# Two mixer layers with a gated feed-forward and final RMS norm

A Trainium2 kernel in Tile, and a series of changes to it. Each change is traced through the code, then its result is given.

The kernel streams weight chunks through `wpool`, splits each into a high and a low float32r part on ScalarE and VectorE, and multiplies into the six `ps_acc` banks. `feat_super` leaves features on the partitions and `tok_super` leaves tokens there, and each hands its finished accumulators to an evacuation function. Side work such as `fox`, `hgrn` and `rwkv` is written as generators in `queue`, which `pump` advances between chunks and which take the two `ps_mix` banks. Semaphores, slots and bank order are generated from the order in which the code accesses the tiles. At the end `ev_part` and `ev_out` add the output products to the residual, `finish_rows` applies the final norm, and DMAs store the rows to `out`.

## The kernel

This version passes the check below. Parts that the changes do not touch are left out, as marked.

~~~python
import math
from contextlib import ExitStack
import concourse.bass as bass
import concourse.tile as tile
from concourse import mybir
from concourse._compat import with_exitstack
from concourse.masks import make_identity
F32 = mybir.dt.float32
F32R = mybir.dt.float32r
U8 = mybir.dt.uint8
AF = mybir.ActivationFunctionType
ALU = mybir.AluOpType
AX = mybir.AxisListType
P = 128
D = 2048
S = 256
NM = 16
L = S + NM
KT = D // P
DFF = 5632
NH = 8
RMS_EPS = 1e-6
LNX_EPS = 64e-5
NEG = -1.0e30
WCH = 1024
EMH = math.exp(-0.5)
RATE2 = 1.2
def bc(ap, n):
    return ap.unsqueeze(len(ap.shape)).to_broadcast(list(ap.shape) + [n])
def bc_mid(ap, n):
    s = list(ap.shape)
    return ap.unsqueeze(1).to_broadcast([s[0], n] + s[1:])
# ... lines 33 to 41 left out
):
    nc = tc.nc
    pe, act, dve, pool = nc.tensor, nc.scalar, nc.vector, nc.gpsimd
    PSUM = bass.MemoryType.PSUM
    const = ctx.enter_context(tc.tile_pool(name="const", bufs=1))
    wpool = ctx.enter_context(tc.tile_pool(name="wpool", bufs=4))
    apool = ctx.enter_context(tc.tile_pool(name="apool", bufs=1))
    ps_acc = ctx.enter_context(tc.tile_pool(name="ps_acc", bufs=6, space=PSUM))
    ps_mix = ctx.enter_context(tc.tile_pool(name="ps_mix", bufs=2, space=PSUM))
    dram = ctx.enter_context(tc.tile_pool(name="dram", bufs=1, space=bass.MemoryType.DRAM))
    def acc_bank():
        b = ps_acc.tile([P, 512], F32, name="acc")
        return b
    def mix_bank():
        b = ps_mix.tile([P, 512], F32, name="mx")
        return b
    queue = []
    credit = [0.0]
    def step():
        while queue:
            try:
                return next(queue[0]) or 1.0
            except StopIteration:
                queue.pop(0)
        return 0.0
    def pump(n):
        credit[0] = min(credit[0] + n, n)
        with ExitStack() as es:
            if behind[0] is not None:
                for ins in splits[-1 - behind[0]]:
                    es.enter_context(tc.issue_after(ins.ins))
            while queue and credit[0] > 0.0:
                credit[0] -= step()
    def drain():
        while queue:
            step()
    rate = [0]
    behind = [None]
    mm_last = [None]
    def split(hi, lo, src):
        return (
            act.copy(hi, src),
            dve.tensor_tensor(lo, src, hi.bitcast(F32), ALU.subtract),
        )
    AHEAD = 3
    plan = []
    loaded = []
    ready = []
    splits = []
    hold = []
    spare = []
    pos = [0, 0]
    def plan_super(w2, c0, ncol, kts, ch=2):
        for k in range(0, len(kts), ch):
            plan.append((w2, kts[k], min(ch, len(kts) - k), c0, ncol))
    def plan_cols(w2, c0, ncol, kts, width=512, ch=2):
        for c in range(c0, c0 + ncol, width):
            plan_super(w2, c, min(width, c0 + ncol - c), kts, ch)
    def load_chunk():
        w2, k0, nk, c0, ncol = plan[pos[0]]
        pos[0] += 1
        st = wpool.tile([P, WCH], F32, name="st", bufs=3)
        n = nk * ncol
        nc.sync.dma_start(
            st[:, :n].rearrange("p (k n) -> p k n", n=ncol),
            w2[k0 * P:(k0 + nk) * P, c0:c0 + ncol].rearrange("(k p) n -> p k n", p=P),
        )
        loaded.append((st[:, :n], ncol))
    def issue_chunk():
        if not loaded:
            load_chunk()
        st, ncol = loaded.pop(0)
        if spare:
            t = T(spare.pop(0), F32R)
            wh, wl = (t[:, i * WCH:i * WCH + st.shape[1]] for i in range(2))
        else:
            wh, wl = (wpool.tile([P, WCH], F32R, name=name)[:, :st.shape[1]] for name in ("wh", "wl"))
        with ExitStack() as es:
            while hold:
                es.enter_context(tc.issue_after(hold.pop().ins))
            splits.append(split(wh, wl, st))
        ready.append(tuple(w.rearrange("p (k n) -> p k n", n=ncol) for w in (wh, wl)))
    def next_chunk(k0, c0, ncol):
        _, pk, nk, pc, pn = plan[pos[1]]
        assert (pk, pc, pn) == (k0, c0, ncol), (plan[pos[1]], k0, c0, ncol)
        pos[1] += 1
        while len(splits) < min(len(plan), pos[1] + AHEAD):
            issue_chunk()
        return nk, ready.pop(0)
    def feat_super(c0, ncol, nkt, hilo, n, evac):
        groups = [(m, min(P, ncol - m)) for m in range(0, ncol, P)]
        accs = [acc_bank() for _ in groups]
        k0 = 0
        while k0 < nkt:
            nk, (wh, wl) = next_chunk(k0, c0, ncol)
            ops = [hilo(k0 + k) for k in range(nk)]
            for i, ((m, mw), a) in enumerate(zip(groups, accs)):
# ... lines 139 to 153 left out
                if k0 + nk == nkt:
                    evac(i, av)
            k0 += nk
            pump(rate[0])
    def total(dst, ps):
        act.copy(dst, ps[:, 1, :])
        return dve.tensor_tensor(dst, ps[:, 0, :], dst, ALU.add)
    def scaled(dst, ps, row):
        total(dst, ps)
        dve.tensor_tensor(dst, dst, row, ALU.mult)
    def tok_super(c0, kts, hilo, evac, ncol=512, head=0, tail=0, hook=None):
        width = min(ncol, 512)
        ch = 1024 // ncol if ncol > 512 else 2
        keys = [(tb, h) for tb in range(2) for h in range(ncol // width)]
        accs = {key: acc_bank()[:, :width] for key in keys}
        nkt = len(kts)
        n = -(-nkt // ch)
        got = {}
        def run(key, ci):
            tb, h = key
            if ci not in got:
                got[ci] = next_chunk(kts[ci * ch], c0, ncol)
            nk, (wh, wl) = got[ci]
            a = accs[key]
            for k in range(nk):
                j = ci * ch + k
                hi, lo = (hilo(kts[j], tb)[:, i, tb * P:(tb + 1) * P] for i in range(2))
                wk, wm = (w[:, k, h * width:(h + 1) * width] for w in (wh, wl))
                pe.matmul(a, hi, wk, start=j == 0, stop=False)
                pe.matmul(a, lo, wk, start=False, stop=False)
                mm_last[0] = pe.matmul(a, hi, wm, start=False, stop=j == nkt - 1)
        for key in keys:
            for ci in range(head):
                run(key, ci)
                if hook:
                    hook("head", key, ci)
        for ci in range(head, n - tail):
            for key in keys:
                run(key, ci)
            pump(rate[0])
        for key in keys:
            for ci in range(n - tail, n):
                run(key, ci)
                if hook:
                    hook("tail", key, ci - n + tail)
            evac(key[0], accs[key], key[1])
    FC = 344
    OUT1_KT = list(range(8, 12)) + list(range(4)) + list(range(12, KT))
    OUT2_KT = list(range(4, 8))
    ALL_KT = list(range(KT))
    plan_cols(w_in[0], 5120, 1024, ALL_KT)
# ... lines 205 to 213 left out
    for c in range(0, DFF, 512):
        plan_super(w_ffn_in[0], c, 512, ALL_KT)
        plan_super(w_ffn_in[0], DFF + c, 512, ALL_KT)
    plan_cols(w_ffn_down[0], 0, D, list(range(DFF // P)), 1024, 1)
    plan_super(w_in2[0], 1024, 512, ALL_KT)
    plan_super(w_in2[0], 4096, P, ALL_KT, 8)
    for c in (0, 2048, 3072, 3584, 4224 + 1024, 4224 + 2048, 4224 + 3072, 4224,
              1536, 512, 2560, 4736 + 1024, 4736 + 2048, 4736 + 3072, 4736):
        plan_super(w_in2[0], c, 512, ALL_KT)
    plan_cols(w_out[0], 0, D, OUT1_KT)
    plan_cols(w_out[0], 0, D, OUT2_KT)
    ident = const.tile([P, P], F32)
    make_identity(nc, ident)
    ones = const.tile([P, P], F32)
    dve.memset(ones, 1.0)
    eps_t = const.tile([P, 2], F32)
# ... lines 230 to 232 left out
    kpool = ctx.enter_context(tc.tile_pool(name="kpool", bufs=1, side="right"))
    mixers = ExitStack()
    cb1 = mixers.enter_context(tc.tile_pool(name="cb1", bufs=1, side="right"))
    tpool = mixers.enter_context(tc.tile_pool(name="tpool", bufs=1, side="right"))
    def T(i, dt=F32):
        t = tpool.tile([P, 2048], dt, name=f"t{i}")
        return t
    def T8(i, dt=F32):
        return T(i, dt).rearrange("p (k t) -> p k t", t=S)
    def T4(i):
        return T(i, F32R).rearrange("p (k a t) -> p k a t", a=2, t=S)
    scr_stack = ExitStack()
    scr = scr_stack.enter_context(tc.tile_pool(name="scr", bufs=2, side="right"))
    x2d = x[0]
    prow = scr.tile([P, 2, P], F32, name="prow", tag="qe1", bufs=1)
    pcol = const.tile([P, 2, P], F32)
    pool.memset(prow, 0.0)
    rows = {}
    fill = [0, 0]
    def add_rows(key, ap, g):
        n = ap.shape[0]
        nc.gpsimd.dma_start(prow[fill[g]:fill[g] + n, g, :], ap)
        rows[key] = (g, fill[g])
        fill[g] += n
    def r128(ap):
        return ap.rearrange("(n p) -> n p", p=P)
    def pv(key, i, n=1):
        g, o = rows[key]
        return pcol[:, g, o + i:o + i + n]
    def param_cols(g):
        b = mix_bank()
        pe.transpose(b[:, :P], prow[:, g, :], ident)
        dve.tensor_copy(pcol[:, g, :], b[:, :P])
    xt = [T(i) for i in (6, 7)]
    def load_x(c0, n):
        for tb in range(2):
            cs = slice(c0, c0 + n)
            nc.sync.dma_start(xt[tb][:, cs], x2d[tb * P:(tb + 1) * P, cs])
    pre_row = scr.tile([16, P], F32, name="pre_row", tag="qe0", bufs=1)
# ... lines 272 to 283 left out
    pre_col = cb1.tile([P, 16], F32)
# ... lines 285 to 287 left out
    def operand(n=S):
        t = apool.tile([P, KT, 2, n], F32R, name="opnd")
        return t
    def split_pair(t, src):
        return split(t[:, :, 0, :], t[:, :, 1, :], src)
    ah = operand()
    def x_pair(kp):
# ... lines 295 to 302 left out
        h = scr.tile([P, 2, S], F32, name="hq", tag="lg")
# ... lines 304 to 310 left out
    def h_ops0(k):
        while x_pairs[0] < min(KT // 2, k // 2 + 3):
            x_pair(x_pairs[0])
            x_pairs[0] += 1
        return h_ops(k)
    def h_ops(k):
        return ah[:, k]
    def h_tok(k, tb):
        return ah[:, k]
    ssq = cb1.tile([P, 2], F32)
    rst = cb1.tile([P, 2], F32)
    rr1 = cb1.tile([P, S], F32, name="rr1")
    dg = cb1.tile([P, S], F32)
    dg_last = [None]
    def inv_norm(dst, src):
        q = act.activation(dst, src, AF.Sqrt, scale=1.0 / D, bias=eps_r)
        dve.reciprocal(dst, dst)
        return q
    def spread(r2):
        dg_last[0] = dve.tensor_tensor(
            dg.rearrange("p (b t) -> p b t", t=P), bc_mid(ident, 2), bc(r2, P), ALU.mult
        )
        b = mix_bank()
        pe.matmul(b[:, :S], ones, dg, start=True, stop=True)
        return b[:, :S]
    def token_sums(b, parts):
        for tb in range(2):
            for i, t in enumerate(parts):
                pe.matmul(
                    b[:, tb:tb + 1], t[:, tb * P:(tb + 1) * P], ones[:, 0:1],
                    start=i == 0, stop=i == len(parts) - 1,
                )
    def row_scales():
        xsq = T(2)
        for tb in range(2):
            act.activation(xsq, xt[tb], AF.Square, accum_out=ssq[:, tb:tb + 1])
            yield
        inv_norm(rst, ssq)
        for _ in range(2):
            yield
        act.copy(rr1, spread(rst))
# ... lines 352 to 355 left out
    bfox = cb1.tile([P, NH], F32)
# ... lines 357 to 365 left out
    cmask = cb1.tile([P, P], F32)
# ... lines 367 to 371 left out
    up_f = const.tile([P, P], F32)
# ... lines 373 to 377 left out
    LEVELS = [16, 8, 4, 2, 1]
    lmask = cb1.tile([P, len(LEVELS), P], U8)
    def block_upper(lev):
        nb = P // lev
        bd = scr.tile([P, P], F32, name="bd", tag="z")
# ... lines 383 to 394 left out
    def level_masks():
        prev = block_upper(32)
        for li, lev in enumerate(LEVELS):
            bd = block_upper(lev)
            mt = scr.tile([P, P], F32, name="mt", tag="pt")
# ... lines 400 to 409 left out
    e127 = cb1.tile([P, P], F32)
    pool.memset(e127, 0.0)
    pool.memset(e127[:, P - 1:P], 1.0)
    lbt = cb1.tile([P, 5, NH], F32)
    omu = const.tile([P, 33], F32)
    oka = const.tile([P, 8], F32)
# ... lines 416 to 430 left out
    queue.append(params())
    def feat_section(c0, evac):
        for s in range(2):
            feat_super(c0 + 512 * s, 512, KT, h_ops0, S, lambda i, ps, s=s: evac(4 * s + i, ps))
# ... lines 435 to 439 left out
    fz = cb1.tile([P, 5, 2, NH], F32)
    def ev_bv(s, tb, ps):
        n = min(FC, 1024 - FC * s)
        act.activation(bv[:, tb, FC * s:FC * s + n], ps[:, :n], AF.Copy, scale=rst[:, tb:tb + 1])
        if n < FC:
            act.activation(fz[:, 0, tb, :], ps[:, n:], AF.Copy, scale=rst[:, tb:tb + 1])
# ... lines 446 to 452 left out
    def pipeline(stages, n):
        for t in range(n + len(stages) - 1):
            for i in reversed(range(len(stages))):
                if 0 <= t - i < n:
                    stages[i](t - i)
                    yield
    exp_last = [None]
    def fox():
# ... lines 461 to 470 left out
        fc = scr.tile([NH, 2, S], F32, name="fc", tag="qe0", bufs=1)
        dve.memset(fc[:, 0, :], 1.0)
        dve.tensor_tensor_scan(fc[:, 1, :], fc[:, 0, :], b[:NH, :S], 0.0, ALU.mult, ALU.add)
        fc_dram = dram.tile([NH, S], F32, name="fc_dram")
# ... lines 475 to 479 left out
        def scores(hd):
            b = banks[hd] = mix_bank()
            pe.matmul(b[:, 0:P], bq[:, hd, 0:P], bk[:, hd, 0:P], start=True, stop=True)
            pe.matmul(b[:, P:3 * P], bq[:, hd, P:S], bk[:, hd, :], start=True, stop=True)
        def maxima(hd):
            b = banks.pop(hd)
            lg = lgs[hd] = scr.tile([P, 3 * P], F32, name="lg", tag="lg")
# ... lines 487 to 490 left out
            st8 = sts[hd] = scr.tile([P, 8], F32, name="st8")
# ... lines 492 to 498 left out
        def normalise(hd):
            lg, st8 = lgs[hd], sts.pop(hd)
            dve.reciprocal(st8[:, 6:8], st8[:, 4:6])
            dve.tensor_scalar(lg[:, 0:P], lg[:, 0:P], st8[:, 6:7], None, ALU.mult)
            dve.tensor_scalar(lg[:, P:], lg[:, P:], st8[:, 7:8], None, ALU.mult)
        def turn(hd):
            lg = lgs.pop(hd)
            b = mix_bank()
            for j in range(3):
                pe.transpose(b[:, j * P:(j + 1) * P], lg[:, j * P:(j + 1) * P], ident)
            pt = pts[hd] = scr.tile([P, 3 * P], F32, name="pt", tag="pt")
            act.copy(pt, b[:, :3 * P])
        def values(hd):
            pt = pts.pop(hd)
            b = mix_bank()
            pe.matmul(b[:, :S], bv[:, 0, hd * P:(hd + 1) * P], pt[:, 0:S], start=True, stop=False)
            pe.matmul(b[:, P:S], bv[:, 1, hd * P:(hd + 1) * P], pt[:, S:], start=False, stop=True)
            act.copy(ob[:, hd, :], b[:, :S])
# ... lines 517 to 520 left out
    def ev_af(j, ps):
        sgn = scr.tile([P, S], F32, name="sgn", tag="pt")
        z = scr.tile([P, S], F32, name="z")
        scaled(z, ps, rr1)
        act.activation(ka[:, j, :], z, AF.Sigmoid, scale=-1.0)
        act.activation(sgn, z, AF.Sigmoid)
        pool.tensor_scalar(ka[:, j, :], ka[:, j, :], lbt[:, 4, j:j + 1], None, ALU.mult)
        pool.tensor_scalar(ba[:, j, :], sgn, lbt[:, 4, j:j + 1], lbt[:, 3, j:j + 1], ALU.mult, ALU.add)
    feat_section(1024, ev_af)
    def log_decay():
        for j in range(0, NH, 2):
            with tc.issue_after(exp_last[0].ins):
                act.activation(ba[:, j:j + 2, :], ba[:, j:j + 2, :], AF.Ln)
            yield
            for i in range(4):
                sl = ba[:, j + i // 2, (i % 2) * P:(i % 2 + 1) * P]
                dve.tensor_tensor_scan(sl, ones, sl, 0.0, ALU.mult, ALU.add)
# ... lines 538 to 543 left out
    def hgrn():
        qes = [scr.tile([P, 4, S], F32, name=f"qe{i}", bufs=1) for i in range(2)]
        kes = [scr.tile([P, 4, S], F32, name=f"ke{i}", bufs=1) for i in range(2)]
# ... lines 547 to 552 left out
        for g in range(2):
            hs = slice(4 * g, 4 * g + 4)
            bsc = None
            for lev in [128, 64, 32] + LEVELS:
                qe, ke = qes[par], kes[par]
                par ^= 1
                def v(t):
                    return t.rearrange("p h (n m) -> p (h n) m", m=2 * lev)
# ... lines 561 to 601 left out
                for tb in range(2):
                    ts = slice(tb * P, (tb + 1) * P)
                    b = mix_bank()
                    b4 = b.rearrange("p (h n) -> p h n", n=P)
                    def asking(t):
                        return t.rearrange("p (n m) -> p n m", m=2 * lev)[:, :, lev - 1:]
                    for h in range(4):
                        for i in range(0, P, 64):
                            ks = slice(tb * P + i, tb * P + i + 64)
                            pe.matmul(
                                asking(b4[i:i + 64, h, i:i + 64]), ke[:, h, ks], asking(qe[:, h, ks]),
                                start=True, stop=True,
                            )
                    def all_asking(t):
                        return t.rearrange("p h (n m) -> p h n m", m=2 * lev)[:, :, :, lev - 1:]
                    for i in range(0, P, 64):
                        r = slice(i, i + 64)
                        dve.copy_predicated(
                            all_asking(scs[r, tb, :, r]), bc_mid(asking(lmask[r, li, r]), 4), all_asking(b4[r, :, r])
                        )
                yield
            dk = scr.tile([P, 2, 4], F32, name="dk")
# ... lines 624 to 626 left out
            b = mix_bank()
            pe.matmul(b[:, :8], e127, dk.rearrange("p b h -> p (b h)"), start=True, stop=True)
            dve.tensor_tensor(
                scs[:, :, :, P - 1], scs[:, :, :, P - 1], b[:, :8].rearrange("p (b h) -> p b h", h=4), ALU.add
            )
            yield
            for tb in range(2):
# ... lines 634 to 641 left out
                st8 = scr.tile([P, 12], F32, name="hst")
                on = scr.tile([P, 4, P], F32, name="on", tag="lg")
# ... lines 644 to 666 left out
    def ev_ag(j, ps):
        z = scr.tile([P, S], F32, name="z")
        scaled(z, ps, rr1)
        act.activation(ga_s[:, j, :], z, AF.Sigmoid)
        pool.tensor_tensor(ga_s[:, j, :], ga_s[:, j, :], z, ALU.mult)
    feat_section(3072, ev_ag)
    def cols(s, n=512):
        return slice(n * s, n * s + n)
    gb_t = [T(0), T(1)]
# ... lines 676 to 694 left out
    def ev_ga(s, tb, ps):
        with tc.issue_after(hgrn_last[0].ins):
            act.activation(ga_t[tb][:, cols(s)], ps, AF.Sigmoid, scale=rst[:, tb:tb + 1])
# ... lines 698 to 700 left out
    def pre_a():
        for q in range(4):
            ks = slice(2 * q, 2 * q + 2)
            split_pair(up["a"][q // 2][:, 2 * (q % 2):2 * (q % 2) + 2], oa[:, ks, :])
            yield
    def up_ops(key):
        return lambda k, tb: up[key][k // 4][:, k % 4]
    up_a = operand()
    up["a"] = [up_a[:, 0:4], up_a[:, 4:8]]
    queue.append(pre_a())
    def ev_ub(s, tb, ps):
        g = gb_t[tb][:, cols(s)]
        dve.tensor_tensor(g, g, ps, ALU.mult)
# ... lines 714 to 717 left out
    scr = scr_stack.enter_context(tc.tile_pool(name="scr2", bufs=2, side="right"))
# ... lines 719 to 722 left out
    def row_of(vec):
        t = T(10)
        nc.gpsimd.dma_start(t, vec.partition_broadcast(P))
        return t
    wrow = row_of(norm_mix_post[0])
    def turn4(src):
        b = mix_bank()
        for i in range(4):
            pe.transpose(b[:, i * P:(i + 1) * P], src[:, i * P:(i + 1) * P], ident)
        return b.rearrange("p (k t) -> p k t", t=P)
    def tok(tb, c0=0):
        return slice(c0 + tb * P, c0 + tb * P + P)
    def ev_merge(s, tb, ps):
        t = ga_t[tb][:, cols(s)]
        dve.tensor_tensor(t, t, ps, ALU.mult)
        pool.tensor_tensor(t, t, gb_t[tb][:, cols(s)], ALU.add)
        queue.append(turn_merged(s, tb))
    def turn_merged(s, tb):
        b = turn4(ga_t[tb][:, cols(s)])
        split(mg[s][:, :, 0, tok(tb)], mg[s][:, :, 1, tok(tb)], b)
        yield
    for s in range(4):
        tok_super(512 * s, ALL_KT[:8], up_ops("a"), lambda tb, ps, h, s=s: ev_merge(s, tb, ps))
    def norm_join(yw, wrow, gkey, opnd, col0, sxx_in, sxx_out):
        sy = cb1.tile([P, 2, 6], F32, name="sy")
        sq = cb1.tile([P, 2, 8], F32, name="sq")
        rt = cb1.tile([P, 2], F32, name="rt")
        def ev(tb, i, ps):
            j = scr.tile([P, 512], F32, name="junk", bufs=2)
            q = act.activation(j, ps, AF.Square, accum_out=sy[:, tb, i:i + 1])
            if i == 0 and tb == 0:
                with tc.issue_after(q.ins):
                    act.preload_act_table(AF.Sqrt)
            if i == 3:
                act.activation(rt[:, tb:tb + 1], sy[:, tb, 3:4], AF.Sqrt, scale=1.0 / D, bias=sy[:, tb, 5:6])
                y = dve.tensor_tensor(yw(tb, 3), ps, wrow[:, cols(3)], ALU.mult)
                r = dve.reciprocal(rt[:, tb:tb + 1], rt[:, tb:tb + 1])
                return r
            dve.tensor_tensor(yw(tb, i), ps, wrow[:, cols(i)], ALU.mult)
            products(tb, i)
            if i == 2:
                dve.tensor_reduce(sy[:, tb, 4:5], sy[:, tb, 0:3], AX.X, ALU.add)
                dve.tensor_scalar(sy[:, tb, 5:6], sy[:, tb, 4:5], 1.0 / D, RMS_EPS, ALU.mult, ALU.add)
        def products(tb, i):
            j = scr.tile([P, 512], F32, name="junk", bufs=2)
            act.activation(j, yw(tb, i), AF.Square, accum_out=sq[:, tb, i:i + 1])
            j = scr.tile([P, 512], F32, name="junk2", bufs=1)
            dve.scalar_tensor_tensor(
                j, yw(tb, i), 1.0, xr[tb][:, cols(i)], ALU.mult, ALU.mult, accum_out=sq[:, tb, 4 + i:5 + i]
            )
        joined = [0, 0]
        turned = [0, 0]
        def join(tb):
            c = joined[tb]
            joined[tb] += 1
            if c == 3:
                products(tb, 3)
            x_ = xr[tb][:, cols(c)]
            return dve.scalar_tensor_tensor(x_, yw(tb, c), rt[:, tb:tb + 1], x_, ALU.mult, ALU.add)
        def turn(tb):
            c = turned[tb]
            turned[tb] += 1
            if joined[tb] <= c:
                join(tb)
            b = turn4(xr[tb][:, cols(c)])
            for i in range(4):
                k = 4 * c + i
                hi, lo = (opnd[:, k, a, tok(tb, col0)] for a in range(2))
                act.activation(hi, b[:, i, :], AF.Copy, scale=pv(gkey, k))
                dve.scalar_tensor_tensor(lo, b[:, i, :], pv(gkey, k), hi.bitcast(F32), ALU.mult, ALU.subtract)
        def need(k, tb, ahead=2):
            while turned[tb] <= min(3, (k + ahead) // 4):
                turn(tb)
        def sums():
            while min(turned) < 4:
                yield
            tot = scr.tile([P, 2, 2], F32, name="tot", bufs=1)
            dve.tensor_reduce(tot[:, 0, :], sq[:, :, 0:4], AX.X, ALU.add)
            dve.tensor_reduce(tot[:, 1, :], sq[:, :, 4:8], AX.X, ALU.add)
            dve.tensor_tensor(sxx_out, rt, tot[:, 0, :], ALU.mult)
            dve.scalar_tensor_tensor(sxx_out, tot[:, 1, :], 2.0, sxx_out, ALU.mult, ALU.add)
            dve.tensor_tensor(sxx_out, sxx_out, rt, ALU.mult)
            dve.tensor_tensor(sxx_out, sxx_out, sxx_in, ALU.add)
        return ev, join, turn, need, sums
    ssq1 = cb1.tile([P, 2], F32)
    ssq2 = cb1.tile([P, 2], F32)
    rst2 = cb1.tile([P, 2], F32)
    rst3 = cb1.tile([P, 2], F32)
# ... lines 811 to 815 left out
    def ev_o(s, tb, ps):
        ev(tb, s, ps)
        if s == 3:
            for _ in range(2):
                join(tb)
    def early(what, key, ci):
        if what == "tail" and key[0] == 1 and ci == 1:
            turn(0)
        if what == "head" and key[0] == 0 and ci == 1:
            turn(1)
# ... lines 826 to 832 left out
    def scale2():
        yield from sums()
        inv_norm(rst2, ssq1)
        yield
    hid = {}
    def hid_at(k):
        if k // 8 not in hid:
            hid[k // 8] = T8((3, 4, 5, 6, 2, 8)[k // 8])
        return hid[k // 8][:, k % 8]
    def f_ops(k, tb):
        need(k, tb)
        return fo[:, k]
    def turn_hid(s, tb, t):
        b = turn4(t)
        k = 4 * s
        hid_at(k)
        act.copy(hid[k // 8][:, k % 8:k % 8 + 4, tok(tb)], b)
        yield
    for s in range(DFF // 512):
        sg = {}
        def ev_gate(tb, ps, h):
            sg[tb] = scr.tile([P, 512], F32, name="sg")
            act.activation(sg[tb], ps, AF.Silu, scale=rst2[:, tb:tb + 1])
        def ev_hid(tb, ps, h):
            t = scr.tile([P, 512], F32, name="ht")
            dve.scalar_tensor_tensor(t, ps, rst2[:, tb:tb + 1], sg[tb], ALU.mult, ALU.mult)
            queue.append(turn_hid(s, tb, t))
# ... lines 860 to 866 left out
    rr3 = const.tile([P, L], F32)
    mrow = T(0)[:NM, :]
    msc = scr.tile([P, 4, S], F32, name="msc", tag="hh", bufs=3)
# ... lines 870 to 885 left out
    HN = DFF // P // 2
    hq = {}
    hpos = [0]
    def hid_ops(k, tb, s):
        p = HN * s + k // 2
        while hpos[0] < min(2 * HN, p + 2):
            c = hpos[0] % HN
            hq[hpos[0]] = scr.tile([P, 2, 2, S], F32R, name="hh", bufs=3)
            hid_at(2 * c)
            split_pair(hq[hpos[0]], hid[c // 4][:, 2 * (c % 4):2 * (c % 4) + 2, :])
            hpos[0] += 1
        return hq[p][:, k % 2]
    drain()
    wrow = row_of(norm_ffn_post[0])
    yd = [T(0), T(1)]
    ev, join, turn, need, sums = norm_join(
        lambda tb, i: yd[i // 2].rearrange("p (b n) -> p b n", n=1024)[:, tb, cols(i % 2)],
        wrow, "in_g", xo, NM, ssq1, ssq2,
    )
    def ev_down(s, tb, ps, h):
        ev(tb, 2 * s + h, ps)
        if s == 1 and h == 1:
            for _ in range(2):
                join(tb)
    def early_down(what, key, ci):
        if key == (1, 1) and ci == 0:
            turn(0)
    for s in range(2):
        tok_super(
            1024 * s, list(range(DFF // P)), lambda k, tb, s=s: hid_ops(k, tb, s),
            lambda tb, ps, h, s=s: ev_down(s, tb, ps, h), ncol=1024, tail=2 if s == 1 else 0, hook=early_down,
        )
    def scale3():
        yield from sums()
        inv_norm(rst3, ssq2)
        act.copy(rr3[:, NM:], spread(rst3))
        yield
    def x_ops0(k):
        for tb in range(2):
            need(k, tb)
        return xo[:, k]
    queue.append(scale3())
    def x_ops(t0):
        return lambda k: xo[:, k, :, t0:]
    def ev_shift(dst, mi, ps, t0, z=None):
        n = L - t0
        if z is None:
            z = rw.tile([P, L], F32, name="z", bufs=2)
# ... lines 934 to 942 left out
    T14 = NM - 2
    def sec(c0, t0, evac):
        feat_super(c0, 512, KT, x_ops(t0), L - t0, evac)
    def k_proj(hf, ops, z):
        kT = kpool.tile([P, 4, L], F32, name="k")
        feat_super(1024 + 512 * hf, 512, KT, ops, L,
                   lambda i, ps: ev_shift(kT[:, i, :], 8 + 4 * hf + i, ps, 0, z()))
        return kT
    x2_dram = dram.tile([2, 2, P, 1024], F32, name="x2tok")
    def keep_residual():
        for hf in range(2):
            for tb in range(2):
                nc.scalar.dma_start(x2_dram[tb, hf], xr[tb][:, 1024 * hf:1024 * hf + 1024])
        yield
    queue.append(keep_residual())
    lt = kpool.tile([P, L], F32, name="lt")
    z_scr = lambda: scr.tile([P, L], F32, name="z", tag="junk", bufs=2)
    def ev_lora(i, ps):
        ev_shift(lt, 32, ps, 0, z_scr())
        act.activation(lt[0:64, :], lt[0:64, :], AF.Tanh)
# ... lines 963 to 968 left out
    mixpool = b2stack.enter_context(tc.tile_pool(name="mixpool", bufs=1, side="right"))
    mixt = mixpool.tile([P, KT, S], F32, name="mixt")
    rwstack = ExitStack()
    rw = rwstack.enter_context(tc.tile_pool(name="rw", bufs=1, side="right"))
    def r4(name, n=L, tag=""):
        t = rw.tile([P, 4, L], F32, name=name, tag=tag or name)
        return t[:, :, :n]
    def conv_half(hf):
        u = rw.tile([P, 4, S + 2], F32, name="u")
        n = S + 2
        def ev_c(i, ps):
            dve.tensor_tensor(u[:, i, :], ps, rr3[:, T14:], ALU.mult)
        def ev_h(i, ps):
            z = rw.tile([P, L], F32, name="z", bufs=2)
            f = 4 * hf + i
            o = mixt[:, 8 + f, :]
            dve.tensor_tensor(z[:, :n], ps, rr3[:, T14:], ALU.mult)
            dve.tensor_tensor(u[:, i, :], u[:, i, :], z[:, :n], ALU.mult)
            act.activation(o, u[:, i, 2:], AF.Copy, scale=pv("conv2", f))
            dve.scalar_tensor_tensor(o, u[:, i, 1:n - 1], pv("conv1", f), o, ALU.mult, ALU.add)
            dve.scalar_tensor_tensor(o, u[:, i, 0:n - 2], pv("conv0", f), o, ALU.mult, ALU.add)
        def ev_g(i, ps):
            z = rw.tile([P, L], F32, name="z", bufs=2)
            g = rw.tile([P, S], F32, name="g", bufs=2)
            o = mixt[:, 8 + 4 * hf + i, :]
            scaled(z[:, :S], ps, rr3[:, NM:])
            act.activation(g, z[:, :S], AF.Sigmoid)
            dve.tensor_tensor(z[:, :S], z[:, :S], o, ALU.mult)
            dve.tensor_tensor(o, z[:, :S], g, ALU.mult)
        def ev_b(i, ps):
            g = rw.tile([P, S], F32, name="g", bufs=2)
            o = mixt[:, 8 + 4 * hf + i, :]
            scaled(g, ps, rr3[:, NM:])
            dve.tensor_tensor(o, o, g, ALU.mult)
# ... lines 1003 to 1006 left out
        sec(base, NM, ev_b)
    def r_proj(hf):
        rT = r4("r", S)
        sec(512 * hf, T14, lambda i, ps: ev_shift(rT[:, i, :], 4 * hf + i, ps, T14))
        return rT
    def v_proj(hf):
        vf = rw.tile([P, 48 + 4 * L], F32, name="v")
        pool.memset(vf[:, 0:48], 0.0)
        vT = vf[:, 48:].rearrange("p (a t) -> p a t", t=L)
        sec(2048 + 512 * hf, 0, lambda i, ps: ev_shift(vT[:, i, :], 16 + 4 * hf + i, ps, 0))
        return vT, vf
    def g_proj(hf):
        def ev(i, ps):
            g = rw.tile([P, S], F32, name="g", bufs=2)
            f = 4 * hf + i
            ev_shift(mixt[:, f, :], 24 + f, ps, T14)
            act.activation(g, mixt[:, f, :], AF.Sigmoid)
            dve.tensor_tensor(mixt[:, f, :], mixt[:, f, :], g, ALU.mult)
        sec(3072 + 512 * hf, T14, ev)
    def c64(t, pi):
        return t.rearrange("p a (c t) -> p a c t", t=64)[:, :, pi::2, :]
    def rwkv(hf, kT, src):
        f0 = 4 * hf
        ARm = rw.tile([P, 4, 32], F32, name="ARm")
        BKm = rw.tile([P, 4, 64], F32, name="BKm")
        vm = rw.tile([P, 4, 64], F32, name="vm")
        for t in (ARm, BKm, vm):
            pool.memset(t, 0.0)
        sw = r4("sw")
        aa = r4("a")
        for j in range(4):
            f = f0 + j
            bs = [mix_bank(), mix_bank()]
            for i in range(2):
                r = slice(64 * i, 64 * i + 64)
                pe.matmul(bs[i][:, :L], wlu[r, f * P:(f + 1) * P], lt[r, :], start=True, stop=True)
            act.activation(sw[:, j, :], bs[0][:, :L], AF.Sigmoid, bias=wa0[:, f:f + 1])
            act.activation(aa[:, j, :], bs[1][:, :L], AF.Sigmoid, bias=wa0[:, 8 + f:9 + f])
            yield 0.7
        kk = r4("kk")
        tmp = r4("tmp")
        for j in range(4):
            act.activation(tmp[:, j, :], kT[:, j, :], AF.Square, scale=pv("k_k", f0 + j))
        for j in range(4):
            dve.tensor_tensor_scan(sw[:, j, :], rmask, sw[:, j, :], 0.0, ALU.mult, ALU.add)
        yield 1.4
        for j in range(4):
# ... lines 1054 to 1075 left out
        AR = rw.tile([P, 2, 4, 2, 2, 64], F32, name="AR")
        BK = rw.tile([P, 2, 4, 2, 2, 64], F32, name="BK")
# ... lines 1078 to 1100 left out
        SS = rw.tile([P, 2, 4, 2, 2, P], F32, name="SS")
        SSm = rw.tile([64, 8, 32], F32, name="SSm")
        nd = dram.tile([72, 32, 32], F32, name="nd")
        xd = dram.tile([72, 1024], F32, name="xd")
# ... lines 1105 to 1144 left out
        decs = rw.tile([P, 4, 4], F32, name="decs")
# ... lines 1146 to 1159 left out
        X = r4("X", tag="kk").rearrange("p a t -> p (a t)")[:72, :1024].rearrange("p (s t) -> p s t", t=32)
        XT = r4("XT", tag="tmp").rearrange("p a t -> p (a t)")[:72, :1024].rearrange("p (s t) -> p s t", t=32)
        pool.memset(X, 0.0)
        pool.memset(X.rearrange("p s t -> p (s t)")[:, ::33], 1.0)
        BKt = rw.tile([P, 2, 4, 2, P], F32, name="BKt")
        BKmt = r4("BKmt", P, tag="ein")[:64]
        UV = rw.tile([P, 2, 4, 2, P], F32, name="UV")
        UVm = rw.tile([64, 4, P], F32, name="UVm")
# ... lines 1168 to 1177 left out
        def turn_meta(src_t, dst, r):
            b = mix_bank()
            for p in range(4):
                pe.transpose(b[0:64, p * P:(p + 1) * P], src_t[:, p, :], ident)
            act.copy(dst[r], b[r, :].rearrange("p (a t) -> p a t", t=P))
# ... lines 1183 to 1210 left out
        TT = rw.tile([P, 16, 64], F32, name="TT", tag="v")
        TTm = rw.tile([32, 8, 32], F32, name="TTm")
        DD = r4("DD", tag="a").rearrange("p a t -> p (a t)")[:, :1024].rearrange("p (s t) -> p s t", t=64)
# ... lines 1214 to 1232 left out
        Z = r4("Z", P, tag="kk")
        Zd = r4("Zd", P, tag="tmp")
        pool.memset(Z, 0.0)
        Rm = rw.tile([32, 512], F32, name="Rm", tag="s2", bufs=2)
# ... lines 1237 to 1245 left out
        yield
        dve.transpose(DD.rearrange("p a t -> p (a t)"), TT.rearrange("p a t -> p (a t)"))
        b = mix_bank()
        for i in range(8):
            pe.matmul(
                b[0:32, i * 64:(i + 1) * 64], TTm[:, i, :], Rm[:, i * 64:(i + 1) * 64], start=True, stop=True
            )
        act.copy(UVm[0:32].rearrange("p a t -> p (a t)"), b[0:32, :])
        yield
        QQ = rw.tile([P, 512], F32, name="QQ", tag="s2", bufs=2)
        bs = [mix_bank(), mix_bank()]
        for i in range(16):
            p, cp, h = i // 4, (i // 2) % 2, i % 2
            for pi in range(2):
                a = 64 * pi
                pe.matmul(
                    bs[pi][a + 32:a + 64, i * 32:(i + 1) * 32],
                    SS[a:a + 32, pi, p, cp, h, a + 32:a + 64], DD[a:a + 32, i, 0:32],
                    start=True, stop=True,
                )
        for pi in range(2):
            r = slice(64 * pi + 32, 64 * pi + 64)
            act.copy(QQ[r, :], bs[pi][r, :])
        yield
        b = mix_bank()
        for i in range(8):
            p, h = i // 2, i % 2
            q = slice(64 * h, 64 * h + 64)
            pe.matmul(
                b[q, p * P + 64 * h:p * P + 64 * h + 64], BKmt[:, p, q], UVm[:, p, q], start=True, stop=True
            )
        for h in range(2):
            q = slice(64 * h, 64 * h + 64)
            act.copy(Z[q, :, q], b[q, :].rearrange("p (a t) -> p a t", t=P)[:, :, q])
        yield
        bs = [mix_bank(), mix_bank()]
        for i in range(16):
            for pi in range(2):
                a = 64 * pi
                pe.matmul(
                    bs[pi][a:a + 32, i * 32:(i + 1) * 32],
                    QQ[a + 32:a + 64, i * 32:(i + 1) * 32], TT[a + 32:a + 64, i, 32:64],
                    start=True, stop=True,
                )
        for pi in range(2):
            r = slice(64 * pi, 64 * pi + 32)
            act.activation(
                TT[r, :, 32:64], bs[pi][r, :].rearrange("p (i t) -> p i t", t=32), AF.Copy, scale=-1.0
            )
        yield
        Y = r4("Y", tag="a").rearrange("p a t -> p (a t)")[:, :1024].rearrange("p (c a t) -> p c a t", c=2, t=P)
        def group_norm(cp):
            yv = Y[:, cp].rearrange("p a (h t) -> p (a h) t", t=64)
            ls = rw.tile([P, 3, 8], F32, name="ls")
            yq = r4("yq", tag="sw").rearrange("p a t -> p (a t)")[:, :512].rearrange("p (g t) -> p g t", t=64)
            dve.tensor_reduce(ls[:, 0, :], yv, AX.X, ALU.add)
            dve.tensor_scalar(ls[:, 0, :], ls[:, 0, :], 1.0 / 64, None, ALU.mult)
            dve.tensor_tensor(yv, yv, bc(ls[:, 0, :], 64), ALU.subtract)
            act.activation(yq, yv, AF.Square)
# ... lines 1305 to 1327 left out
        for c in range(4):
# ... lines 1329 to 1342 left out
            R = rw.tile([P, 4, P], F32, name="R", tag="s2", bufs=2)
# ... lines 1344 to 1382 left out
    prow2 = rw.tile([16, P], F32, name="prow2")
# ... lines 1384 to 1387 left out
    wa0 = rw.tile([P, 16], F32, name="wa0")
    dve.tensor_copy(wa0, b[:, :16])
    rmask = rw.tile([P, L], F32, name="rmask")
# ... lines 1391 to 1393 left out
    bd64 = rw.tile([P, P], F32, name="bd64")
# ... lines 1395 to 1397 left out
    swap = rw.tile([P, P], F32, name="swap")
    dve.tensor_copy(swap[:, 0:64], ident[:, 64:P])
    dve.tensor_copy(swap[:, 64:P], ident[:, 0:64])
    mk = rw.tile([P, 2, P], F32, name="mk")
# ... lines 1402 to 1407 left out
    mkm = rw.tile([64, 32], F32, name="mkm")
# ... lines 1409 to 1411 left out
    wlu = rw.tile([P, 1024], F32, name="wlu")
# ... lines 1413 to 1432 left out
    x0 = [rw.tile([P, 2, 2, S], F32R, name="x0", tag="wlu"), rw.tile([P, 4, 2, S], F32R, name="x1", tag="BK")]
# ... lines 1434 to 1436 left out
    done = [N0]
    def mix_ops(k):
        if k not in OUT1_KT:
            return mo[:, k]
        i = OUT1_KT.index(k)
        while done[0] < min(12, i // 2 * 2 + 6):
            j = OUT1_KT[done[0]]
            split_pair(mo[:, j:j + 2], mixt[:, j:j + 2, :])
            done[0] += 2
        return mo[:, k] if i >= N0 else x0[0][:, i] if i < 2 else x0[1][:, i - 2]
    xt2 = [mixt[:, 8:12, :], mixt[:, 12:16, :], mixt[:, 0:4, :], rw.tile([P, 4, S], F32, name="x3", tag="u")]
    def x_cols(tb, s):
        return xt2[2 * tb + s // 2][:, 2 * (s % 2):2 * (s % 2) + 2, :].rearrange("p a t -> p (a t)")
    def ev_part(s, tb, ps):
        if s == 0 and tb == 0:
            for i in range(4):
                nc.scalar.dma_start(xt2[i].rearrange("p a t -> p (a t)"), x2_dram[i // 2, i % 2])
        dve.tensor_tensor(x_cols(tb, s), x_cols(tb, s), ps, ALU.add)
    for s in range(4):
        tok_super(512 * s, OUT1_KT, lambda k, tb: mix_ops(k), lambda tb, ps, h, s=s: ev_part(s, tb, ps))
    drain()
    for j in (4, 6):
        split_pair(mo[:, j:j + 2], mixt[:, j:j + 2, :])
    gfr = rw.tile([P, D], F32, name="gfr", tag="AR")
    nc.gpsimd.dma_start(gfr, norm_f_g.partition_broadcast(P))
    fs = rw.tile([P, 2, 8], F32, name="fs")
    def ev_out(s, tb, ps):
        xs = x_cols(tb, s)
        dve.tensor_tensor(xs, xs, ps, ALU.add)
        sqj = rw.tile([P, 512], F32, name="sqj", tag="s2", bufs=2)
        act.activation(sqj, xs, AF.Square, accum_out=fs[:, tb, s:s + 1])
        if s < 2 + tb:
            pool.tensor_tensor(xs, xs, gfr[:, 512 * s:512 * s + 512], ALU.mult)
    def finish_rows(tb):
        dve.tensor_reduce(fs[:, tb, 4:5], fs[:, tb, 0:4], AX.X, ALU.add)
        act.activation(fs[:, tb, 5:6], fs[:, tb, 4:5], AF.Sqrt, scale=1.0 / D, bias=eps_r)
        dve.reciprocal(fs[:, tb, 6:7], fs[:, tb, 5:6])
        rs = fs[:, tb, 6:7]
        for s in (0, 3, 1, 2):
            xs = x_cols(tb, s)
            if s >= 2 + tb:
                dve.scalar_tensor_tensor(xs, xs, rs, gfr[:, 512 * s:512 * s + 512], ALU.mult, ALU.mult)
            elif s == 1:
                act.activation(xs, xs, AF.Copy, scale=rs)
            else:
                dve.tensor_scalar(xs, xs, rs, None, ALU.mult)
        for hf in range(2):
            (nc.sync, nc.scalar)[hf].dma_start(
                out[0, tb * P:(tb + 1) * P, 1024 * hf:1024 * hf + 1024],
                xt2[2 * tb + hf].rearrange("p a t -> p (a t)"),
            )
    for s in range(2):
        tok_super(512 * s, OUT2_KT, lambda k, tb: mix_ops(k), lambda tb, ps, h, s=s: ev_out(s, tb, ps))
    chunks = {}
    for tb in range(2):
        for s in range(2, 4):
            a = acc_bank()
            for k in OUT2_KT:
                if k % 2 == 0 and tb == 0:
                    chunks[s, k] = next_chunk(k, 512 * s, 512)[1]
                wh, wl = (w[:, k % 2, :] for w in chunks[s, k - k % 2])
                hi, lo = (mix_ops(k)[:, i, tb * P:(tb + 1) * P] for i in range(2))
                pe.matmul(a, hi, wh, start=k == OUT2_KT[0], stop=False)
                pe.matmul(a, lo, wh, start=False, stop=False)
                pe.matmul(a, hi, wl, start=False, stop=k == OUT2_KT[-1])
            ev_out(s, tb, a)
        finish_rows(tb)
    rwstack.close()
    b2stack.close()
_INS = [
# ... lines 1507 to 1512 left out
_OUT_SHAPE = (1, S, D)
def kernel(**inputs):
# ... lines 1515 to 1519 left out
    for name in _INS:
        a = _np.ascontiguousarray(inputs[name])
        arrays[f"in_{name}_dram"] = a
        args.append(
            nc.dram_tensor(f"in_{name}_dram", a.shape, mybir.dt.from_np(a.dtype), kind="ExternalInput").ap()
        )
    args.append(nc.dram_tensor("out_0_dram", _OUT_SHAPE, F32, kind="ExternalOutput").ap())
# ... lines 1527 to 1531 left out
~~~

## The check

Each version is built for the chip and then run in the instruction-level simulator with its race detector on. The run must end, and the outputs must be finite and agree with the reference within bounds. A version can fail by a data race (a PSUM bank conflict among them), a semaphore race, a deadlock, NaN or inf, wrong values, a read of memory that it has not written, or a refusal by the build. The simulator fills memory that was never written with NaN and refuses most reads of bytes that still belong to an earlier tile. Tile gives a tile its slot at its first write; tiles of one tag take their slots in the order in which the code first writes them, while other ready work may be reordered; a deadlock over slots is found when the kernel is built.

## Change 1, to the kernel above

~~~diff
--- before.py
+++ after.py
@@ -1460,6 +1460,11 @@
     gfr = rw.tile([P, D], F32, name="gfr", tag="AR")
     nc.gpsimd.dma_start(gfr, norm_f_g.partition_broadcast(P))
     fs = rw.tile([P, 2, 8], F32, name="fs")
+    def ev_last(h, ps):
+        xs = x_cols(1, 3)[:, 256 * h:256 * h + 256]
+        dve.tensor_tensor(xs, xs, ps, ALU.add)
+        sqj = rw.tile([P, 512], F32, name="sqj", tag="s2", bufs=2)
+        act.activation(sqj[:, :256], xs, AF.Square, accum_out=fs[:, 1, 3 + h:4 + h])
     def ev_out(s, tb, ps):
         xs = x_cols(tb, s)
         dve.tensor_tensor(xs, xs, ps, ALU.add)
@@ -1468,20 +1473,26 @@
         if s < 2 + tb:
             pool.tensor_tensor(xs, xs, gfr[:, 512 * s:512 * s + 512], ALU.mult)
     def finish_rows(tb):
-        dve.tensor_reduce(fs[:, tb, 4:5], fs[:, tb, 0:4], AX.X, ALU.add)
-        act.activation(fs[:, tb, 5:6], fs[:, tb, 4:5], AF.Sqrt, scale=1.0 / D, bias=eps_r)
-        dve.reciprocal(fs[:, tb, 6:7], fs[:, tb, 5:6])
-        rs = fs[:, tb, 6:7]
-        for s in (0, 3, 1, 2):
+        dve.tensor_reduce(fs[:, tb, 5:6], fs[:, tb, 0:4 + tb], AX.X, ALU.add)
+        act.activation(fs[:, tb, 6:7], fs[:, tb, 5:6], AF.Sqrt, scale=1.0 / D, bias=eps_r)
+        dve.reciprocal(fs[:, tb, 7:8], fs[:, tb, 6:7])
+        rs = fs[:, tb, 7:8]
+        for s in (3, 0, 2, 1):
             xs = x_cols(tb, s)
             if s >= 2 + tb:
                 dve.scalar_tensor_tensor(xs, xs, rs, gfr[:, 512 * s:512 * s + 512], ALU.mult, ALU.mult)
-            elif s == 1:
+            elif s < 2:
                 act.activation(xs, xs, AF.Copy, scale=rs)
             else:
                 dve.tensor_scalar(xs, xs, rs, None, ALU.mult)
-        for hf in range(2):
-            (nc.sync, nc.scalar)[hf].dma_start(
+        if tb:
+            oc, src = out[0, P:2 * P], xt2[2].rearrange("p a t -> p (a t)")
+            nc.sync.dma_start(oc[:, 0:512], src[:, 0:512])
+            nc.sync.dma_start(oc[:, 1024:2048], xt2[3].rearrange("p a t -> p (a t)"))
+            nc.scalar.dma_start(oc[:, 512:1024], src[:, 512:1024])
+            return
+        for hf in (1, 0):
+            (nc.scalar, nc.sync)[hf].dma_start(
                 out[0, tb * P:(tb + 1) * P, 1024 * hf:1024 * hf + 1024],
                 xt2[2 * tb + hf].rearrange("p a t -> p (a t)"),
             )
@@ -1490,16 +1501,22 @@
     chunks = {}
     for tb in range(2):
         for s in range(2, 4):
-            a = acc_bank()
-            for k in OUT2_KT:
-                if k % 2 == 0 and tb == 0:
-                    chunks[s, k] = next_chunk(k, 512 * s, 512)[1]
-                wh, wl = (w[:, k % 2, :] for w in chunks[s, k - k % 2])
-                hi, lo = (mix_ops(k)[:, i, tb * P:(tb + 1) * P] for i in range(2))
-                pe.matmul(a, hi, wh, start=k == OUT2_KT[0], stop=False)
-                pe.matmul(a, lo, wh, start=False, stop=False)
-                pe.matmul(a, hi, wl, start=False, stop=k == OUT2_KT[-1])
-            ev_out(s, tb, a)
+            parts = 2 if (s, tb) == (3, 1) else 1
+            for h in range(parts):
+                cs = slice(512 * h // parts, 512 * (h + 1) // parts)
+                a = acc_bank()[:, :512 // parts]
+                for k in OUT2_KT:
+                    if k % 2 == 0 and tb == 0:
+                        chunks[s, k] = next_chunk(k, 512 * s, 512)[1]
+                    wh, wl = (w[:, k % 2, cs] for w in chunks[s, k - k % 2])
+                    hi, lo = (mix_ops(k)[:, i, tb * P:(tb + 1) * P] for i in range(2))
+                    pe.matmul(a, hi, wh, start=k == OUT2_KT[0], stop=False)
+                    pe.matmul(a, lo, wh, start=False, stop=False)
+                    pe.matmul(a, hi, wl, start=False, stop=k == OUT2_KT[-1])
+                if parts == 2:
+                    ev_last(h, a)
+            if parts == 1:
+                ev_out(s, tb, a)
         finish_rows(tb)
     rwstack.close()
     b2stack.close()
~~~

The change computes the last accumulator of row block 1 in two 256-column halves through `ev_last`, shifts the statistics columns of `fs`, reorders the scaling in `finish_rows` and re-divides the output stores. Two things are to be checked: whether every column of `fs` that `finish_rows` reduces is written and kept apart from its results, and whether the stores carry each scaled column to its own place in `out`.

For row block 0, `ev_out` writes `fs[:, tb, s:s + 1]` for `s` 0 to 3, and `finish_rows(0)` reduces `0:4`. For row block 1, `ev_out` runs for `s` 0, 1 and 2, and `ev_last` writes `fs[:, 1, 3 + h:4 + h]`, columns 3 and 4. The reduction over `0:4 + tb` covers exactly those five. Sum, root and reciprocal go to columns 5, 6 and 7 of eight, so no statistic is overwritten. Each half has its own `acc_bank()`, is multiplied with weight columns `cs`, and is squared before any factor of `gfr`.

`x_cols(1, s)` places `s` 0 and 1 in `xt2[2]`, and 2 and 3 in `xt2[3]`. Block 1 stores `src[:, 0:512]`, `src[:, 512:1024]` and all of `xt2[3]` to columns 0:512, 512:1024 and 1024:2048 of rows 128:256. Block 0 sends `xt2[hf]` to column `1024 * hf`. `ev_out` applies `gfr` where `s < 2 + tb`, and `finish_rows` where `s >= 2 + tb`, so slice 3 of block 1 gets it once. The stores read slices that the scaling wrote, and the generated waits order them. All 2048 columns land in place.

Verdict: it passes the check.

Result: the version passed the check.

## Change 2, on top of change 1

~~~diff
--- before.py
+++ after.py
@@ -1485,14 +1485,8 @@
                 act.activation(xs, xs, AF.Copy, scale=rs)
             else:
                 dve.tensor_scalar(xs, xs, rs, None, ALU.mult)
-        if tb:
-            oc, src = out[0, P:2 * P], xt2[2].rearrange("p a t -> p (a t)")
-            nc.sync.dma_start(oc[:, 0:512], src[:, 0:512])
-            nc.sync.dma_start(oc[:, 1024:2048], xt2[3].rearrange("p a t -> p (a t)"))
-            nc.scalar.dma_start(oc[:, 512:1024], src[:, 512:1024])
-            return
-        for hf in (1, 0):
-            (nc.scalar, nc.sync)[hf].dma_start(
+        for hf in range(2):
+            (nc.sync, nc.scalar)[hf].dma_start(
                 out[0, tb * P:(tb + 1) * P, 1024 * hf:1024 * hf + 1024],
                 xt2[2 * tb + hf].rearrange("p a t -> p (a t)"),
             )
~~~

The change replaces the separate store arrangements for the two row blocks in `finish_rows` with one loop of two 1024-column stores, on `nc.sync` and `nc.scalar`. Two things are to be checked: whether the four stores together cover `out` with the matching `xt2` tiles, and whether each store is ordered after the scaling of both column slices of its tile.

The destination of each store is rows `tb * P:(tb + 1) * P` and columns `1024 * hf:1024 * hf + 1024`, and its source is `xt2[2 * tb + hf]`. `x_cols` selects `xt2[2 * tb + s // 2]`, so tile `2 * tb + hf` holds slices `2 * hf` and `2 * hf + 1`, which are the 1024 columns from `1024 * hf`. Four stores of 128 by 1024 fill the 256 by 2048 elements of `out` once each.

In `for s in (3, 0, 2, 1)` slices 0 and 1 are scaled by `act.activation` and slices 2 and 3 by a `dve` instruction. The `nc.sync` store therefore reads a tile that ScalarE finished, and the `nc.scalar` store one that VectorE finished. Each store names the whole tile and stands after both scalings, so it gets a wait on the writers of both slices.

The store on ScalarE's stream waits for VectorE, whose scaling needs the `Sqrt` activation. That activation stands ahead of the store in the same stream, so no circle forms. No printed line writes `xt2` after its store.

Verdict: it passes the check.

Result: the version passed the check.

## Change 3, to the kernel above

~~~diff
--- before.py
+++ after.py
@@ -90,6 +90,8 @@
     splits = []
     hold = []
     spare = []
+    home_of = {}
+    hold_at = {}
     pos = [0, 0]
     def plan_super(w2, c0, ncol, kts, ch=2):
         for k in range(0, len(kts), ch):
@@ -111,12 +113,16 @@
         if not loaded:
             load_chunk()
         st, ncol = loaded.pop(0)
-        if spare:
+        if len(splits) in home_of:
+            t = T(home_of[len(splits)], F32R)
+            wh, wl = (t[:, i * WCH:i * WCH + st.shape[1]] for i in range(2))
+        elif spare:
             t = T(spare.pop(0), F32R)
             wh, wl = (t[:, i * WCH:i * WCH + st.shape[1]] for i in range(2))
         else:
             wh, wl = (wpool.tile([P, WCH], F32R, name=name)[:, :st.shape[1]] for name in ("wh", "wl"))
         with ExitStack() as es:
+            hold.extend(hold_at.pop(len(splits), ()))
             while hold:
                 es.enter_context(tc.issue_after(hold.pop().ins))
             splits.append(split(wh, wl, st))
@@ -161,7 +167,7 @@
     def scaled(dst, ps, row):
         total(dst, ps)
         dve.tensor_tensor(dst, dst, row, ALU.mult)
-    def tok_super(c0, kts, hilo, evac, ncol=512, head=0, tail=0, hook=None):
+    def tok_super(c0, kts, hilo, evac, ncol=512, head=0, tail=0, hook=None, early=False):
         width = min(ncol, 512)
         ch = 1024 // ncol if ncol > 512 else 2
         keys = [(tb, h) for tb in range(2) for h in range(ncol // width)]
@@ -190,6 +196,9 @@
         for ci in range(head, n - tail):
             for key in keys:
                 run(key, ci)
+            if early and ci >= n - tail - 4:
+                while len(splits) < pos[1] + min(6, 8 - (n - tail - ci)):
+                    issue_chunk()
             pump(rate[0])
         for key in keys:
             for ci in range(n - tail, n):
@@ -215,6 +224,7 @@
         plan_super(w_ffn_in[0], c, 512, ALL_KT)
         plan_super(w_ffn_in[0], DFF + c, 512, ALL_KT)
     plan_cols(w_ffn_down[0], 0, D, list(range(DFF // P)), 1024, 1)
+    home_of.update({len(plan): 3, len(plan) + 1: 4})
     plan_super(w_in2[0], 1024, 512, ALL_KT)
     plan_super(w_in2[0], 4096, P, ALL_KT, 8)
     for c in (0, 2048, 3072, 3584, 4224 + 1024, 4224 + 2048, 4224 + 3072, 4224,
@@ -725,10 +735,12 @@
         nc.gpsimd.dma_start(t, vec.partition_broadcast(P))
         return t
     wrow = row_of(norm_mix_post[0])
+    turn_last = [None]
+    rt_last = [None]
     def turn4(src):
         b = mix_bank()
         for i in range(4):
-            pe.transpose(b[:, i * P:(i + 1) * P], src[:, i * P:(i + 1) * P], ident)
+            turn_last[0] = pe.transpose(b[:, i * P:(i + 1) * P], src[:, i * P:(i + 1) * P], ident)
         return b.rearrange("p (k t) -> p k t", t=P)
     def tok(tb, c0=0):
         return slice(c0 + tb * P, c0 + tb * P + P)
@@ -754,15 +766,16 @@
                 with tc.issue_after(q.ins):
                     act.preload_act_table(AF.Sqrt)
             if i == 3:
-                act.activation(rt[:, tb:tb + 1], sy[:, tb, 3:4], AF.Sqrt, scale=1.0 / D, bias=sy[:, tb, 5:6])
+                rt_last[0] = act.activation(rt[:, tb:tb + 1], sy[:, tb, 3:4], AF.Sqrt, scale=1.0 / D, bias=sy[:, tb, 5:6])
                 y = dve.tensor_tensor(yw(tb, 3), ps, wrow[:, cols(3)], ALU.mult)
                 r = dve.reciprocal(rt[:, tb:tb + 1], rt[:, tb:tb + 1])
                 return r
-            dve.tensor_tensor(yw(tb, i), ps, wrow[:, cols(i)], ALU.mult)
-            products(tb, i)
             if i == 2:
                 dve.tensor_reduce(sy[:, tb, 4:5], sy[:, tb, 0:3], AX.X, ALU.add)
                 dve.tensor_scalar(sy[:, tb, 5:6], sy[:, tb, 4:5], 1.0 / D, RMS_EPS, ALU.mult, ALU.add)
+            dve.tensor_tensor(yw(tb, i), ps, wrow[:, cols(i)], ALU.mult)
+            if i < 2:
+                products(tb, i)
         def products(tb, i):
             j = scr.tile([P, 512], F32, name="junk", bufs=2)
             act.activation(j, yw(tb, i), AF.Square, accum_out=sq[:, tb, i:i + 1])
@@ -775,8 +788,8 @@
         def join(tb):
             c = joined[tb]
             joined[tb] += 1
-            if c == 3:
-                products(tb, 3)
+            if c >= 2:
+                products(tb, c)
             x_ = xr[tb][:, cols(c)]
             return dve.scalar_tensor_tensor(x_, yw(tb, c), rt[:, tb:tb + 1], x_, ALU.mult, ALU.add)
         def turn(tb):
@@ -906,15 +919,24 @@
         ev(tb, 2 * s + h, ps)
         if s == 1 and h == 1:
             for _ in range(2):
-                join(tb)
-    def early_down(what, key, ci):
-        if key == (1, 1) and ci == 0:
-            turn(0)
+                joins = join(tb)
+            if tb == 1:
+                for i in (4, 5):
+                    hold_at[list(home_of)[0] + i] = [joins, rt_last[0]]
     for s in range(2):
         tok_super(
             1024 * s, list(range(DFF // P)), lambda k, tb, s=s: hid_ops(k, tb, s),
-            lambda tb, ps, h, s=s: ev_down(s, tb, ps, h), ncol=1024, tail=2 if s == 1 else 0, hook=early_down,
+            lambda tb, ps, h, s=s: ev_down(s, tb, ps, h), ncol=1024, tail=2 if s == 1 else 0,
+            early=s == 1,
         )
+    def at_work(n, after):
+        b = mix_bank()
+        for _ in range(n):
+            with tc.issue_after(after.ins):
+                after = pe.matmul(b[:, :2 * P], ident, pcol.rearrange("p a n -> p (a n)"), start=True, stop=True)
+    at_work(5, mm_last[0])
+    turn(0)
+    at_work(2, turn_last[0])
     def scale3():
         yield from sums()
         inv_norm(rst3, ssq2)
~~~

The change issues weight chunks earlier near the end of the down projection, places two in `T(3)` and `T(4)`, defers some `products`, moves `turn(0)` and adds `at_work` matmuls. Two things are to be checked: whether the slots of the early chunks are released by readers that do not wait on those chunks, and whether the deferred `products` read `xr` before `join` overwrites it and fill `sq` before `sums`.

Let E be `len(plan)` at `home_of.update`, the first `w_in2` chunk. The second down pass has 44 steps with `tail=2`, so the early issue runs at `ci` 38 to 41 with targets `pos[1]` plus 4, 5, 6 and 6. It issues E-2, then E-1 and E, then E+1 and E+2, then E+3. E and E+1 go to `T(3)` and `T(4)`. Those slots held `hid[0]` and `hid[1]`, read last by `split_pair` for pairs 22 to 29, while `hpos` is already 43 at `ci` 39. Each other chunk, if it comes from `wpool`, takes the slot of the chunk just run for all four keys. None of these readers needs E or later.

`join` calls `products(tb, c)` for `c >= 2` before its own `dve.scalar_tensor_tensor` writes `x_`, so `xr` is still the old residual. Blocks 0 and 1 are done in `ev`, ahead of the joins. `sums` passes `while min(turned) < 4`, and the `turn` call that takes `turned` to 4 returns with blocks 2 and 3 joined, so all eight columns of `sq` are written for both row blocks. The bank of `at_work` has no reader and is released after its matmuls.

Verdict: it passes the check.

Result: the version passed the check.

## Change 4, to the kernel above

~~~diff
--- before.py
+++ after.py
@@ -617,7 +617,7 @@
                     for i in range(0, P, 64):
                         r = slice(i, i + 64)
                         dve.copy_predicated(
-                            all_asking(scs[r, tb, :, r]), bc_mid(asking(lmask[r, li, r]), 4), all_asking(b4[r, :, r])
+                            scs[r, tb, :, r], bc_mid(lmask[r, li, r], 4), b4[r, :, r]
                         )
                 yield
             dk = scr.tile([P, 2, 4], F32, name="dk")
~~~

The change makes `dve.copy_predicated` in `hgrn` cover whole 64-by-64 blocks of `scs`, `lmask` and `b4` in place of the columns selected by `asking` and `all_asking`. Two things are to be checked: whether every element of `b4` that the copy reads was written by this level's matmuls, and whether `lmask` is zero at every added column so that `scs` keeps its earlier values there.

Each matmul writes `asking(b4[i:i + 64, h, i:i + 64])`, and `asking` keeps columns `lev - 1:` of every group of `2 * lev`. At `lev` 16 a group has 32 columns and the matmuls write 15 to 31. Columns 0 to 14 of each group in `b` get no write from this level. The new source `b4[r, :, r]` names all 64 columns of the block for four heads, so it reads 30 unwritten columns per head on each partition.

`b` is a fresh `mix_bank()`, one of two slots in `ps_mix` through which every earlier `mx` tile has passed. The unwritten columns still hold bytes of those earlier tiles, and the check refuses such a read.

The predicate `bc_mid(lmask[r, li, r], 4)` decides only which elements reach `scs`. It does not shorten the source operand, which the instruction streams in full, so a zero there cannot prevent the read. Where the predicate is zero a chip would read stale words and store none of them in `scs`; it is the simulator's rule that is broken. The first such `dve.copy_predicated` stops the run on the PSUM bank `b`.

Verdict: it reads memory that it has not written, or goes out of bounds.

Result: the version read memory that it had not written, or went out of bounds.

~~~text
RuntimeError: Attempt to read data for psum tensor mx_3105 (id: 89) accessed memory that's potentially conflicting with
  - mx_374 (line 56, id: 14)
  - mx_2525 (line 56, id: 68)
  - mx_2762 (line 56, 
~~~

## Change 5, on top of change 1

~~~diff
--- before.py
+++ after.py
@@ -1263,9 +1263,7 @@
                     SS[a:a + 32, pi, p, cp, h, a + 32:a + 64], DD[a:a + 32, i, 0:32],
                     start=True, stop=True,
                 )
-        for pi in range(2):
-            r = slice(64 * pi + 32, 64 * pi + 64)
-            act.copy(QQ[r, :], bs[pi][r, :])
+            act.copy(QQ[a + 32:a + 64, :], b[a + 32:a + 64, :])
         yield
         b = mix_bank()
         for i in range(8):
~~~

The change removes the two copies from `bs[pi]` into `QQ` after the matmul loops and puts one `act.copy` from `b` in the body of the loop over `i`. Two things are to be checked: whether `b` at that point names a bank whose rows `a + 32:a + 64` these matmuls wrote, and whether both row groups of `QQ` are written before the later matmuls read them.

The matmuls of this step write `bs[pi][a + 32:a + 64, ...]`. The name `b` was last bound a few lines above, at the `b = mix_bank()` whose eight matmuls write `b[0:32, i * 64:(i + 1) * 64]` for `UVm`. That tile has partitions 0 to 31 written and no others. The added line stands in the body of `for i`, after the loop over `pi`, so `a` is 64 each time it runs. Its source is therefore rows 96 to 127 of the `UVm` bank.

No matmul wrote those rows under this tile. `ps_mix` has two slots that all `mx` tiles share, so the rows still hold an earlier tile's bytes, and the read is refused at the first copy, with `i` 0. On a chip `QQ` would take stale values, so the fault is real.

There is a second fault: `a` is never 0 at the copy, so `QQ[32:64, :]` is not written at all, and the later matmuls with `pi` 0 read it. The copies come before those matmuls in the code, so the bad bank read is likely met first.

Verdict: it reads memory that it has not written, or goes out of bounds.

Result: the version read memory that it had not written, or went out of bounds.

~~~text
RuntimeError: Attempt to read data for psum tensor mx_14189 (id: 340) accessed memory that's potentially conflicting with
  - mx_13858 (line 56, id: 330)
~~~

## Change 6, on top of change 1

~~~diff
--- before.py
+++ after.py
@@ -1501,22 +1501,16 @@
     chunks = {}
     for tb in range(2):
         for s in range(2, 4):
-            parts = 2 if (s, tb) == (3, 1) else 1
-            for h in range(parts):
-                cs = slice(512 * h // parts, 512 * (h + 1) // parts)
-                a = acc_bank()[:, :512 // parts]
-                for k in OUT2_KT:
-                    if k % 2 == 0 and tb == 0:
-                        chunks[s, k] = next_chunk(k, 512 * s, 512)[1]
-                    wh, wl = (w[:, k % 2, cs] for w in chunks[s, k - k % 2])
-                    hi, lo = (mix_ops(k)[:, i, tb * P:(tb + 1) * P] for i in range(2))
-                    pe.matmul(a, hi, wh, start=k == OUT2_KT[0], stop=False)
-                    pe.matmul(a, lo, wh, start=False, stop=False)
-                    pe.matmul(a, hi, wl, start=False, stop=k == OUT2_KT[-1])
-                if parts == 2:
-                    ev_last(h, a)
-            if parts == 1:
-                ev_out(s, tb, a)
+            a = acc_bank()
+            for k in OUT2_KT:
+                if k % 2 == 0 and tb == 0:
+                    chunks[s, k] = next_chunk(k, 512 * s, 512)[1]
+                wh, wl = (w[:, k % 2, :] for w in chunks[s, k - k % 2])
+                hi, lo = (mix_ops(k)[:, i, tb * P:(tb + 1) * P] for i in range(2))
+                pe.matmul(a, hi, wh, start=k == OUT2_KT[0], stop=False)
+                pe.matmul(a, lo, wh, start=False, stop=False)
+                pe.matmul(a, hi, wl, start=False, stop=k == OUT2_KT[-1])
+            ev_out(s, tb, a)
         finish_rows(tb)
     rwstack.close()
     b2stack.close()
~~~

The change computes all four final accumulators at full 512-column width and evacuates each through `ev_out`, leaving `ev_last` unused and `finish_rows` as it is. Two things are to be checked: whether every column of `fs` in the reduction over `0:4 + tb` is written for both values of `tb`, and whether each column slice of `x_cols` is multiplied by `gfr` and the row scale exactly once.

`finish_rows` reduces `fs[:, tb, 0:4 + tb]`, four columns for row block 0 and five for row block 1. With this loop every accumulator goes to `ev_out`, which writes `fs[:, tb, s:s + 1]` for `s` 0 to 3. Row block 0 has columns 0 to 3 written and reads 0 to 3. Row block 1 has the same four written and reads 0 to 4. The only writer of `fs[:, 1, 4:5]` was `ev_last` with `h` 1, and nothing calls it now. No memset covers `fs` in this stretch, since the tile is allocated directly before `ev_last` and its results go to columns 5, 6 and 7.

The `gfr` factor is intact. `ev_out` multiplies where `s < 2 + tb` and `finish_rows` where `s >= 2 + tb`, so slice 3 of row block 1 is multiplied once, in `finish_rows`, and each slice gets `rs` once.

The failure is the `dve.tensor_reduce` of `finish_rows(1)`. Column 4 of `fs` still holds the bytes of whatever tile used that SBUF before, so the read is refused. On a chip the stale word would enter the mean square and spoil row block 1.

Verdict: it reads memory that it has not written, or goes out of bounds.

Result: the version read memory that it had not written, or went out of bounds.

~~~text
RuntimeError: Attempt to read data for sbuf tensor fs_17719 (id: 2479) accessed memory that's potentially conflicting with
  - t4_7431 (line 238, id: 1084)
~~~

## Change 7, on top of change 1

~~~diff
--- before.py
+++ after.py
@@ -1036,12 +1036,12 @@
         aa = r4("a")
         for j in range(4):
             f = f0 + j
-            bs = [mix_bank(), mix_bank()]
-            for i in range(2):
-                r = slice(64 * i, 64 * i + 64)
-                pe.matmul(bs[i][:, :L], wlu[r, f * P:(f + 1) * P], lt[r, :], start=True, stop=True)
-            act.activation(sw[:, j, :], bs[0][:, :L], AF.Sigmoid, bias=wa0[:, f:f + 1])
-            act.activation(aa[:, j, :], bs[1][:, :L], AF.Sigmoid, bias=wa0[:, 8 + f:9 + f])
+            b = mix_bank()
+            pe.matmul(b[:, :L], wlu[0:64, f * P:(f + 1) * P], lt[0:64, :], start=True, stop=True)
+            act.activation(sw[:, j, :], b[:, :L], AF.Sigmoid, bias=wa0[:, f:f + 1])
+            b = mix_bank()
+            pe.matmul(b[:, :L], wlu[64:P, f * P:(f + 1) * P], lt[64:P, :], start=True, stop=True)
+            act.activation(aa[:, j, :], b[:, :L], AF.Sigmoid, bias=wa0[:, 8 + f:9 + f])
             yield 0.7
         kk = r4("kk")
         tmp = r4("tmp")
~~~

The change replaces the pair `bs` in the `sw` and `aa` loop of `rwkv` with a bank `b` taken, filled and evacuated separately for each of the two matmuls. Two things are to be checked: whether each activation reads the bank and operand half that belong to it before the slot is reused, and whether every later use of `bs` in `rwkv` still follows an assignment meant for it.

In each `j` the first matmul takes `wlu[0:64, f * P:(f + 1) * P]` and `lt[0:64, :]` and fills `b[:, :L]`, 272 of 512 columns. The next line reads that tile into `sw[:, j, :]` with bias `wa0[:, f:f + 1]`. Only then is `b` bound to a new `mix_bank()`, which takes partitions `64:P` of both operands and goes to `aa[:, j, :]` with bias `wa0[:, 8 + f:9 + f]`. These are the halves that `r = slice(64 * i, 64 * i + 64)` gave for `i` 0 and 1. An instruction keeps the tile it was built with, so rebinding `b` changes nothing already issued. A slot is reused only after its tile's matmul and activation, and both stand before the `yield 0.7`, so no bank is held across a pump.

The step needs one of the two `ps_mix` slots at a time, where the version it starts from took a pair.

The printed later uses of `bs` in `rwkv` are the product for `QQ` and the product of `QQ` with `TT`. Each has its own `bs = [mix_bank(), mix_bank()]` directly above its loop, and its copies read that pair. Neither reads the pair removed here.

Verdict: it passes the check.

Result: the version passed the check.
